# A change to a kernel

A Trainium2 kernel in raw Bass. Each change is traced through the code before it is run; then its result is given, and at the end why.

## The inputs

From the reference program:

~~~python
D_MODEL = 1024
BATCH = 1
SEQ = 512
DEPTH = 2
HEAD_DIM = 64
MLA_HEADS = 8
MLA_NOPE = 64
MLA_ROPE = 32
MLA_V = 64
MLA_Q_LORA = 384
MLA_KV_LORA = 256
ROPE_THETA = 10000.0
SWA_HEADS = 8
SWA_KV_HEADS = 2
SWA_WINDOW = 128
REL_BUCKETS = 32
REL_MAX_DIST = 128
FOX_HEADS = 16
D_FF = 4 * D_MODEL
D_PLE = 256
BLOCK_Q = 128
DN_ALPHA = (2 * DEPTH) ** 0.25
DN_BETA = (8 * DEPTH) ** -0.25
NORM_EPS = 1e-5
NEG_INF = -1e30
N_EVEN = (DEPTH + 1) // 2
N_ODD = DEPTH // 2
EVEN_SPLIT = (MLA_Q_LORA, MLA_KV_LORA, MLA_ROPE, SWA_HEADS * HEAD_DIM,
              SWA_KV_HEADS * HEAD_DIM, SWA_KV_HEADS * HEAD_DIM)
EVEN_IN = MLA_Q_LORA + MLA_KV_LORA + MLA_ROPE + (SWA_HEADS + 2 * SWA_KV_HEADS) * HEAD_DIM
EVEN_MIX = MLA_HEADS * MLA_V + SWA_HEADS * HEAD_DIM
ODD_SPLIT = (FOX_HEADS * HEAD_DIM, FOX_HEADS * HEAD_DIM, FOX_HEADS * HEAD_DIM, FOX_HEADS)
ODD_IN = 3 * FOX_HEADS * HEAD_DIM + FOX_HEADS
ODD_MIX = FOX_HEADS * HEAD_DIM
DEPTH_2 = 1
GLA_HEADS = 4
GLA_DK = 64
def setup_inputs(seed=0):
    out = dict(first_inputs(seed))
    for name, value in second_inputs(seed + 1).items():
        if name != "x":
            out[name + "_2"] = value
    return out
def setup_inputs(seed=0):
    import zlib
    import numpy as np
    out = dict(_drawn_inputs(seed))
    spreads = {}
    factors = {'ev_q_norm': 8.0,
     'ev_kv_norm': 8.0,
     'ev_sinks': 32.602,
     'ple_b_gate': 7.487,
     'b_gate_2': 8.0,
     'gla_norm_g_2': 7.882,
     'norm2_g_2': 4.797,
     'norm_f_g_2': 22.575,
     'rel_bias': 3.003}
    for name, (base, spread) in spreads.items():
        noise = np.random.default_rng([zlib.crc32(name.encode()), seed]).standard_normal(out[name].shape)
        drawn = base * np.exp(spread * noise) if base else spread * noise
        out[name] = __import__('jax').numpy.asarray(drawn.astype(out[name].dtype))
    for name, factor in factors.items():
        out[name] = (out[name] * factor).astype(out[name].dtype)
    return out
~~~

## The kernel

This version passes the check below. Parts that the changes do not touch are left out, as marked.

~~~python
from contextlib import ExitStack
import numpy as np
import concourse.bass as bass
from concourse import mybir
F32 = mybir.dt.float32
F32R = mybir.dt.float32r
ALU = mybir.AluOpType
ACT = mybir.ActivationFunctionType
P = 128
S = 512
T = S // P
D = 1024
KD = D // P
# ... lines 14 to 21 left out
HD = 64
MLA_H, SWA_H, FOX_H = 8, 8, 16
# ... lines 24 to 26 left out
BUCKETS, MAX_DIST, WINDOW = 32, 128, 128
D_FF, D_FF2 = 4096, 2816
HT_TILES = D_FF // P
PLE_K = 2
# ... lines 31 to 36 stand in the diff
          ("fox", 24), ("out1", 8), ("up1", 32), ("down1", 32), ("ple1", 10),
          ("gla", 24), ("out2", 8), ("ffn", 44), ("down2", 22)]
FIRST, CHUNKS = {}, 0
for _name, _n in STAGES:
# ... lines 41 to 44 left out
CAUSAL_S = [(0, 0), (2, 0), (0, 128), (1, 0)]
WINDOW_S = [(0, 0), (0, 128), (1, 0), (1, 256)]
# ... lines 47 to 87 left out
        self.engine, self.sem, self.n, self.extra = engine, sem, 0, 0
# ... lines 89 to 111 left out
def program(nc, d, out):
    ctx = ExitStack()
    with ctx:
        def sb(name, shape, dt=F32, at=ctx):
            return at.enter_context(nc.sbuf_tensor(name, shape, dt))
        def sem(name):
            return ctx.enter_context(nc.semaphore(name))
        X = sb("X", [P, T, D])
        XTH = sb("XTH", [P, KD, S], F32R)
        XTL = sb("XTL", [P, KD, S], F32R)
# ... lines 122 to 124 left out
        IDENT = sb("IDENT", [P, P])
        MASKROW = sb("MASKROW", [P, S])
        CHUNKTRI = sb("CHUNKTRI", [P, P])
        IDENT_R = sb("IDENT_R", [P, P], F32R)
        TRI_R = sb("TRI_R", [P, P], F32R)
        CHUNKTRI_R = sb("CHUNKTRI_R", [P, P], F32R)
# ... lines 131 to 136 stand in the diff
        ONE = sb("ONE", [P, 1])
        MV = sb("MV", [P, T, 2])
        STD = sb("STD", [P, T])
        RSTD = sb("RSTD", [P, T])
# ... lines 141 to 144 left out
        PS = ctx.enter_context(nc.psum_tensor("PS", [P, 8, S], F32))
        PSF = PS[:, :, :].rearrange("p b n -> p (b n)")
# ... lines 147 to 159 left out
        ROPET = sb("ROPET", [P, S], at=prepare)
        prepare.close()
        gates = ExitStack()
        STEPS = sb("STEPS", [P, 7 * P], at=gates)
# ... lines 164 to 170 stand in the diff
        LF = sb("LF", [P, T * RANK], at=gates)
        gates.close()
        attend = ExitStack()
        AQH = sb("AQH", [P, 2, S], F32R, at=attend)
# ... lines 175 to 181 left out
        first = ExitStack()
# ... lines 183 to 204 left out
        CC_ROWS = sb("CC_ROWS", [RANK, S], at=second)
        CTOK = sb("CTOK", [P, T, RANK], at=second)
# ... lines 207 to 215 left out
        YN = HT[:, 16:24, :].rearrange("p (t k) n -> p t (k n)", t=T)
# ... lines 217 to 225 left out
        third = ExitStack()
# ... lines 227 to 231 left out
        OT = sb("OT", [P, T, 512], at=third)
        CW = sb("CW", [P, T, 3], at=third)
        U = sb("U", [P, T, S + 2], at=third)
# ... lines 235 to 242 stand in the diff
        KK = sb("KK", [P, 2, S], at=third)
        QIH = sb("QIH", [P, 2, P], F32R, at=third)
        QIL = sb("QIL", [P, 2, P], F32R, at=third)
# ... lines 246 to 273 left out
        TWH = sb("TWH", [P, KD, P], F32R, at=narrow)
        TWL = sb("TWL", [P, KD, P], F32R, at=narrow)
# ... lines 276 to 279 left out
        def key_lo(h, n=1):
            return (XTH if h < T else XTL)[:, T + h % T:T + h % T + n, :]
# ... lines 282 to 344 left out
        gates_logit = sem("fgate_logits")
        gates_ln = sem("fgate_ln")
        gates_z = sem("fgate_z")
        gates_log = sem("fgate_log")
        gates_sum = sem("fgate_sums")
        gates_rows = sem("fgate_rows")
# ... lines 351 to 370 left out
        gla_small = sem("gla_small")
        gla_prep = sem("gla_prep")
# ... lines 373 to 404 left out
        def _(sp):
# ... lines 406 to 415 left out
            def load_row(h):
# ... lines 417 to 420 left out
                src = d["gate_rows"][h - FOX0:h - FOX0 + 1, :].to_broadcast([P, S])
                sp.dma_start(BC[:, h % 2, :], src).then_inc(bc_landed[h % 2], 16)
# ... lines 423 to 435 left out
        def _(pool):
# ... lines 437 to 449 left out
            def stage(hi, lo, src, done):
                own(pool.tensor_scalar(hi, src, 1.0, 1.0, ALU.mult, ALU.mult))
                pool.tensor_tensor(lo, src, hi.bitcast(F32), ALU.subtract).then_inc(done, 1)
# ... lines 453 to 471 left out
            for half, (here, done) in enumerate(((half_landed, half_lo), (landed[0], lo_split))):
# ... lines 473 to 476 left out
                pool.tensor_tensor(WL[:, 0, w], RW[:, 0, w], WH[:, 0, w].bitcast(F32),
                                   ALU.subtract).then_inc(done, 1)
# ... lines 479 to 549 left out
        def _(pe):
            def mm(o, a, b, start, stop):
                return pe.matmul(o, a, b, start=start, stop=stop)
# ... lines 553 to 559 left out
            def mm3(o, ah, al, bh, bl, start, stop):
                mm(o, ah, bh, start, False)
                mm(o, ah, bl, False, False)
                return mm(o, al, bh, False, stop)
# ... lines 564 to 594 left out
            def features(c, bank, r=0, freed=None, steps=None):
                columns, k_tiles = (0, P, 2 * P, 3 * P), KD
                for k in range(k_tiles):
                    cc, u = c + k // 2, UNIT * (k % 2)
                    if k % 2 == 0:
                        chunk(cc, r)
                    for m, col in enumerate(columns):
                        if freed is not None and k == 0:
                            pe.wait_ge(mix_out, freed + m + 1)
                        w = slice(u + col, u + col + P)
                        x = mm3(PS[:, bank + m, :], WH[:, cc % WS, w], WL[:, cc % WS, w],
                                XTH[:, k, :], XTL[:, k, :], k == 0, k == k_tiles - 1)
                    if k % 2:
                        x.then_inc(chunk_used, 1)
                        if steps:
                            for step, t in steps[k // 2]:
                                step(t)
# ... lines 612 to 672 left out
            def qk(h):
# ... lines 674 to 682 left out
                rows = slice(a, a + (96 if kind == "mla" else HD))
                for step, (i, _) in enumerate(block_order(kind)):
                    k0 = max(0, i - 1) * P if kind == "swa" else 0
                    n = (i + 1) * P - k0
                    bank, col = (WINDOW_S if kind == "swa" else CAUSAL_S)[i]
# ... lines 688 to 696 left out
                    elif step % 2:
                        for j, _ in CAUSAL_ORDER[step - 1:step + 1]:
                            bank, col = CAUSAL_S[j]
# ... lines 700 to 719 left out
            def pv(h):
                window = kind_of(h) == "swa"
                s, v, bank = h % 2, h // 2 % 2, 6 + h % 2
# ... lines 723 to 760 left out
            def turn_tile(b, t):
# ... lines 762 to 772 left out
                src = YN[:, t, :] if kind == "rms" else X[:, t, :]
# ... lines 774 to 811 left out
            def hidden(c, groups, g0):
                def one(g, r):
                    if g >= 2:
                        pe.wait_ge(relued, g0 + g - 1 + 2 * r)
                    features(c + 4 * g, 4 * (g % 2), 8 * r)
# ... lines 817 to 840 left out
            def embed_tile(c, layer, half, t):
# ... lines 842 to 848 left out
                for k in range(PLE_K):
                    w = slice(UNIT * k, UNIT * (k + 1))
                    x = mm3(PS[:, t, :], EH[:, k, ts], EL[:, k, ts],
# ... lines 852 to 856 left out
            def gate_half(c, b=None, freed=None):
                def one(k, t):
                    ts, w = slice(t * P, (t + 1) * P), slice(UNIT * (k % 2), UNIT * (k % 2 + 1))
                    cc = (c + k // 2) % WS
                    return mm3(PS[:, 4 + t, :], XTH[:, k, ts], XTL[:, k, ts], WH[:, cc, w], WL[:, cc, w],
# ... lines 862 to 898 left out
            def biases(n):
# ... lines 900 to 904 left out
                for e in range(2):
                    h = 2 * n + e
                    x = mm(PS[:, 6 + e, 0:3 * P], REL[:, h:h + 1].to_broadcast([BUCKETS + 1, P]),
# ... lines 908 to 912 left out
            def opening(k, a, b, first):
                u = UNIT * (k % 2)
                for t in range(T):
                    ts = slice(t * P, (t + 1) * P)
                    mm(PS[:, 4 + t, 0:Q_LORA], a[:, k, ts], b[:, k // 2, u:u + Q_LORA], first, False)
                w = slice(u + Q_LORA, u + UNIT)
                return mm(PS[:, 0, :], b[:, k // 2, w], a[:, k, :], first, False)
            for ks in ((0,), (1,), (2, 3)):
                for k in ks:
                    pe.wait_ge(xt_hi, (1, 2, 3, 3)[k])
                    pe.wait_ge(hi_split, (1, 2, 4, 4)[k])
                    opening(k, XTH, WH, k == 0)
                for k in ks:
# ... lines 926 to 929 left out
                    opening(k, XTH, WL, False)
                for k in ks:
                    pe.wait_ge(xt_ready, k + 1)
                    x = opening(k, XTL, WH, False)
                if k % 2:
                    x.then_inc(chunk_used, 1)
            for k in range(4, KD):
# ... lines 937 to 940 left out
                for t in range(T):
                    ts = slice(t * P, (t + 1) * P)
                    mm3(PS[:, 4 + t, 0:Q_LORA], XTH[:, k, ts], XTL[:, k, ts],
                        WH[:, cc % WS, u:u + Q_LORA], WL[:, cc % WS, u:u + Q_LORA], k == 0, k == KD - 1)
                w = slice(u + Q_LORA, u + UNIT)
                x = mm3(PS[:, 0, :], WH[:, cc % WS, w], WL[:, cc % WS, w], XTH[:, k, :], XTL[:, k, :],
# ... lines 947 to 950 left out
            for k in range(KD):
# ... lines 952 to 954 left out
                for t in range(T):
# ... lines 956 to 958 left out
                    mm3(PS[:, 1 + t, 0:384], XTH[:, k, ts], XTL[:, k, ts],
# ... lines 960 to 963 left out
                x = mm3(PS[:, 5, :], WH[:, cc % WS, w], WL[:, cc % WS, w], XTH[:, k, :], XTL[:, k, :],
# ... lines 965 to 969 left out
            def turn_latent(n):
                f = LATENTS[n]
                for t in range(T):
                    x = pe.transpose(PS[:, 2 + n, t * P:(t + 1) * P], CQ[:, t, f * P:(f + 1) * P], IDENT[:, :])
                x.then_inc(lat_turned, 1)
            for k in range(KD):
# ... lines 976 to 978 left out
                for m in (2, 0, 1, 3) if k == 0 else range(4):
# ... lines 980 to 984 left out
                    x = mm3(PS[:, (6 + m) % 8, :], WH[:, cc % WS, w], WL[:, cc % WS, w],
                            XTH[:, k, :], XTL[:, k, :], k == 0, k == KD - 1)
# ... lines 987 to 995 left out
            for k in range(2):
                for m in (2, 3, 0, 1):
# ... lines 998 to 1000 left out
                    x = mm3(PS[:, m, :], WH[:, FIRST["kn"] % WS, w], WL[:, FIRST["kn"] % WS, w],
# ... lines 1002 to 1006 left out
            def late_piece(n):
# ... lines 1008 to 1010 left out
                for m in range(4):
                    w = slice(u + P * m, u + P * (m + 1))
                    if n in (3, 4):
                        k, ts = n - 3, slice(P * m, P * (m + 1))
                        x = mm3(PS[:, m, :], CTH[:, 3 + k, ts], CTL[:, 3 + k, ts],
                                WH[:, cc % WS, u:u + UNIT], WL[:, cc % WS, u:u + UNIT], k == 0, k == 1)
                    else:
                        k = n if n < 3 else n - 5
                        x = mm3(PS[:, 4 + m, :], WH[:, cc % WS, w], WL[:, cc % WS, w],
# ... lines 1020 to 1045 left out
                hidden(FIRST[name_up], groups, g0)
                down(FIRST[name_down], k_tiles, groups, g0, k0)
            block_end(0, "out0", "up0", "down0", 8, 0, 32, 0)
            boundary(1, FIRST["ple0"], lambda t: embed_tile(FIRST["ple0"], 0, 0, t))
# ... lines 1050 to 1083 stand in the diff
            tokens(chunk0 + 16, 0)
            pe.wait_ge(evac, 10)
            def first_scores(h):
                pe.wait_ge(evac, E_FOX - 1)
                qk(h)
            tokens(chunk0 + 20, 4, steps=[[], [(first_scores, FOX0)], [(qk, FOX0 + 1)], []])
            attend(FOX0)
            block_end(3, "out1", "up1", "down1", 8, 8, 32, 32)
            boundary(4, FIRST["ple1"], lambda t: embed_tile(FIRST["ple1"], 1, 0, t))
            embedding(FIRST["ple1"], 1, 4)
            c = FIRST["gla"]
            boundary(5, c)
# ... lines 1096 to 1109 stand in the diff
            pe.wait_ge(gla_prep, 3)
            tokens(c + 8, 0)
            pe.wait_ge(evac, 14)
            pe.wait_ge(gla_prep, 4)
            for f in range(2):
                for t in range(T):
                    o = PS[:, 4 + f, t * P:(t + 1) * P]
                    mm(o, GLH[:, t, f * P:(f + 1) * P], CHUNKTRI_R[:, :], True, False)
                    x = mm(o, GLL[:, t, f * P:(f + 1) * P], CHUNKTRI_R[:, :], False, True)
            x.then_inc(gla_small, 1)
            def score(t):
# ... lines 1121 to 1125 left out
                for h in range(GLA_H):
                    rows, p = slice(DK * (h % 2), DK * (h % 2 + 1)), h // 2
                    mm3(PS[:, 4 + h % 2, P * p:P * (p + 1)], KIH[rows, p, :], KIL[rows, p, :],
                        QIH[rows, p, :], QIL[rows, p, :], True, True)
                if t == 0:
                    pe.wait_ge(gla_keys, 1)
                for p in range(2):
                    x = pe.transpose(PS[:, 5, P * (p + 2):P * (p + 3)], KK[:, p, t * P:(t + 1) * P], IDENT[:, :])
                x.then_inc(gla_scored, 1)
            def key_values(t):
# ... lines 1136 to 1138 left out
                for e in range(2):
                    rows = slice(GCH * e, GCH * (e + 1))
                    for p in range(2):
                        w = slice(2 * DV * p, 2 * DV * (p + 1))
                        x = mm3(PS[:, 6 + e, w], KTH[rows, P * p:P * (p + 1)], KTL[rows, P * p:P * (p + 1)],
                                VH[rows, t, w], VL[rows, t, w], True, True)
                x.then_inc(gla_kv, 1)
            def output(t):
                pe.wait_ge(gla_states, t + 1)
                pe.wait_ge(gla_parts, t + 1)
                for p in range(2):
                    w = slice(2 * DV * p, 2 * DV * (p + 1))
                    for e in range(2):
                        mm3(PS[:, 6, w], QEH[:, e, p, :], QEL[:, e, p, :],
                            STH[:, e, p, :], STL[:, e, p, :], e == 0, False)
                    for h in (2 * p, 2 * p + 1):
                        w = slice(DV * h, DV * (h + 1))
                        x = mm3(PS[:, 6, w], SMH[:, w], SML[:, w], VH[:, t, w], VL[:, t, w],
                                False, h % 2 == 1)
                x.then_inc(gla_out, 1)
            def turn_output(t):
# ... lines 1160 to 1164 left out
                for f in range(GLA_H):
                    x = pe.transpose(PS[:, turned_bank(t), f * P:(f + 1) * P], OT[:, t, f * P:(f + 1) * P], IDENT[:, :])
                x.then_inc(out_turned, 1)
            s, v, o, f = score, key_values, output, turn_output
            features(c + 12, 0, freed=0, steps=[[], [(s, 0)], [(v, 0)], [(o, 0), (s, 1)]])
            features(c + 16, 0, freed=4, steps=[[(v, 1)], [(o, 1), (s, 2)], [(f, 0), (v, 2)],
                                                [(o, 2), (s, 3)]])
            features(c + 20, 0, freed=8, steps=[[(f, 1), (v, 3)], [(o, 3)], [(f, 2)], []])
# ... lines 1173 to 1187 left out
            for k in (4, 5):
                pe.wait_ge(conv_lo, k - 3)
                wide(c + k, 0, XTH[:, k, :], XTL[:, k, :], False)
            pe.wait_ge(conv_lo, 4)
            wide_end(c + 6, *((XTH[:, k, :], XTL[:, k, :]) for k in (6, 7)))
# ... lines 1193 to 1196 left out
        def _(ve):
            own = Order(ve, ve_own)
            M, A, SUB, MAX, MIN = ALU.mult, ALU.add, ALU.subtract, ALU.max, ALU.min
            def spread(ap, n, at=1):
                shape = list(ap.shape)
                return ap.unsqueeze(at).to_broadcast(shape[:at] + [n] + shape[at:])
# ... lines 1203 to 1206 left out
            for k in range(2):
                ve.wait_ge(xt_hi, k + 1)
                ve.tensor_tensor(XTL[:, k, :], XS[:, k, :], XTH[:, k, :].bitcast(F32), SUB).then_inc(xt_ready, 1)
            for j in range(1, 4):
                w = slice(2 * j, 2 * j + 2)
# ... lines 1212 to 1217 stand in the diff
            ve.tensor_scalar(NSINK[:, :], SINK[:, :], -1.0, None, M).then_inc(consts_made, 1)
            ve.wait_ge(chunk_used, FIRST["ckv"])
            ve.tensor_copy(CQ[:, 0, 0:Q_LORA], PS[:, 4, 0:Q_LORA]).then_inc(bank_out, 1)
# ... lines 1221 to 1239 left out
            ve.tensor_tensor(ROT[HD:96, 2, :], ROT[HD:96, 0, :], ROT[HD:96, 1, :], A).then_inc(k_rotated, 1)
# ... lines 1241 to 1247 left out
            ve.tensor_tensor(CMV[:, :, 1], CMV[:, :, 0], CMV[:, :, 1], A).then_inc(lat_sq, 1)
# ... lines 1249 to 1254 left out
            for n, f in enumerate(LATENTS):
# ... lines 1256 to 1260 left out
                ve.scalar_tensor_tensor(CTL[:, f, :], PS[:, 2 + n, :], GAIN[:, f:f + 1],
                                        CTH[:, f, :].bitcast(F32), M, SUB).then_inc(lat_lo, 1)
            ve.wait_ge(k_turned_hi, 1)
            ve.tensor_tensor(key_lo(0)[HD:96, 0, :], ROT[HD:96, 2, :], KMH[HD:96, 0, :].bitcast(F32),
                             SUB).then_inc(k_turned_lo, 1)
            for e in range(2):
                ve.wait_ge(plain_out, 1 + e)
                for m in range(0, T, 2):
                    h = 2 * m + e
                    ve.tensor_tensor(key_lo(h, 3)[0:HD, 0::2, :], PS[HD * e:HD * (e + 1), m:m + 2, :],
                                     KMH[0:HD, h:h + 3:2, :].bitcast(F32), SUB).then_inc(keys_lo, 1)
# ... lines 1272 to 1274 left out
            def rope(h, n, done):
# ... lines 1276 to 1278 left out
                ve.scalar_tensor_tensor(QM[HD:96, hs, :], PS[HD:96, b, :], -MLA_SCALE, spread(rope_k, n),
                                        M, M).then_inc(done, 1)
                own.settled()
            def rope_sum(h, n):
                q = QM[HD:96, h:h + n, :]
                return ve.tensor_tensor(q, q, turned_part(h, n), A)
# ... lines 1285 to 1291 left out
            ve.tensor_tensor(AQL[0:96, 0, :], QM[0:96, 0, :], AQH[0:96, 0, :].bitcast(F32),
                             SUB).then_inc(first_staged, 1)
            rope_sum(2, 2).then_inc(queries_summed, 1)
            ve.wait_ge(queries_summed, 1)
            def sums(h):
                kind, s = kind_of(h), h % prob_slots(h)
                ve.wait_ge(expd, 4 * (h + 1))
                if kind == "swa":
                    ve.wait_ge(sunk, h - 7)
                    own(ve.tensor_tensor(SM[:, s, :], SM[:, s, :], ES[:, s, :], A))
                ve.reciprocal(SM[:, s, :], SM[:, s, :]).then_inc(summed, 1)
            def mask(h):
# ... lines 1304 to 1310 left out
                for i, in_bank in block_order(kind):
                    n = min(i + 1, 2) * P if kind == "swa" else (i + 1) * P
                    at = (WINDOW_AT if kind == "swa" else CAUSAL_AT)[i]
                    bank, col = (WINDOW_S if kind == "swa" else CAUSAL_S)[i]
# ... lines 1315 to 1323 left out
                    x = ve.tensor_tensor_reduce(out=probs(h)[:, at:at + n], in0=PS[:, bank, col:col + n],
                                                in1=other, scale=1.0, scalar=init, op0=A, op1=MIN,
                                                accum_out=MN[:, s, i:i + 1])
                    x.then_inc(masked, 1)
            def exp_bias(h):
                if h >= FOX0:
# ... lines 1330 to 1333 left out
                    own(ve.tensor_tensor(nb, mn, cq, SUB))
                    ve.tensor_tensor(nb, nb, cq, A).then_inc(biased, 1)
            def probs_lo(h):
                n = 896 if kind_of(h) == "swa" else 1280
                ve.wait_ge(pt_hi, h + 1)
                ve.tensor_tensor(PTL[:, h % 2, 0:n], PSF[:, turned_col(h):turned_col(h) + n],
                                 PTH[:, h % 2, 0:n].bitcast(F32), SUB).then_inc(pt_lo, 1)
            def out_lo(h):
                rows, tile = slice(HD * (h % 2), HD * (h % 2 + 1)), out_tile(h)
                ve.wait_ge(o_hi, h + 1)
                ve.tensor_tensor(XTL[rows, tile, :], PS[rows, 6 + h % 2, :],
                                 XTH[rows, tile, :].bitcast(F32), SUB).then_inc(o_lo, 1)
# ... lines 1346 to 1380 left out
            def affine(n, t):
# ... lines 1382 to 1386 left out
                ve.tensor_tensor(X[:, t, :], X[:, t, :], G[:, 1, :], A).then_inc(y_ready, 1)
            def boundary(b, end, embedding_layer=None):
                add, kind, n = BOUND[b]
                layer = kind == "layer"
                def residual(t):
                    if add:
# ... lines 1393 to 1397 left out
                        if layer:
                            sums = PSF[:, D * t:D * (t + 1)]
                            own(ve.scalar_tensor_tensor(sums, X[:, t, :], a, sums, M, A,
# ... lines 1401 to 1403 left out
                        else:
                            ve.scalar_tensor_tensor(X[:, t, :], X[:, t, :], a, PSF[:, D * t:D * (t + 1)],
                                                    M, A).then_inc(var_ready, 1)
# ... lines 1407 to 1410 left out
                def normed_tile(t):
                    x, scale_t, done = X[:, t, :], RSTD[:, t:t + 1], last_centred if t == T - 1 else centred
                    if layer:
                        ve.tensor_scalar(x, PSF[:, D * t:D * (t + 1)], MV[:, t, 0:1], scale_t,
                                         A, M).then_inc(done, 1)
                    elif b < 7:
                        ve.wait_ge(var_ready, 4 * n + t + 1)
                        ve.tensor_scalar(YN[:, t, :], x, scale_t, None, M).then_inc(done, 1)
# ... lines 1419 to 1424 left out
                if embedding_layer is not None:
                    ve.wait_ge(emb_hi, embedding_layer + 1)
                    ve.tensor_tensor(EL[:, :, :], ER[:, :, :], EH[:, :, :].bitcast(F32), SUB).then_inc(emb_ready, 1)
                def split(k, ts=slice(0, S)):
                    y = YT[:, k, ts]
                    if k == 0 and layer:
                        own(ve.tensor_scalar(y, y, GAINS[:, n, 0:1], BIASES[:, n, 0:1], M, A))
                    elif k == 0 and kind:
                        own(ve.tensor_scalar(y, y, GAINS[:, n, 0:1], None, M))
                    if k < SPLIT_K or not kind:
                        own(ve.tensor_copy(XTH[:, k, ts], y))
                    ve.tensor_tensor(XTL[:, k, ts], y, XTH[:, k, ts].bitcast(F32), SUB).then_inc(xt_ready, 1)
# ... lines 1437 to 1494 left out
            def gated_hidden(c, r0):
                def one(g, bank, r):
                    ve.wait_ge(gated, g + 1 + 2 * r)
                    h = HT[:, bass.ds(2 * g + 4 * r, 2), :]
                    ve.tensor_tensor(h, PS[:, bank + 2:bank + 4, :], GT[:, :, :], M).then_inc(relued, 1)
# ... lines 1500 to 1509 left out
            def split_tile(k, r=0):
                h = HT[:, k + 2 * r, :]
                own(ve.tensor_copy(HSH[:, k % 2, :], h))
                ve.tensor_tensor(HSL[:, k % 2, :], h, HSH[:, k % 2, :].bitcast(F32), SUB).then_inc(hs_ready, 1)
# ... lines 1514 to 1521 left out
            def add_embedding(t, w, n, layer, half):
                ve.wait_ge(emb_x, n + t + 1)
                if not half:
                    return ve.tensor_tensor(X[:, t, w], X[:, t, w], SG[:, t, :], A)
                ve.tensor_tensor(X[:, t, w], X[:, t, w], PS[:, t, :], A).then_inc(var_ready if layer else y_ready, 1)
# ... lines 1527 to 1531 left out
            def embedding(c, layer, b):
                for half in range(2):
                    w = slice(UNIT * half, UNIT * (half + 1))
                    n = 8 * layer + 4 * half
                    for t in range(T):
# ... lines 1537 to 1540 left out
                        ve.tensor_tensor(SG[:, t, :], PS[:, 4 + t, :], BG[:, w], A).then_inc(emb_z, 1)
# ... lines 1542 to 1562 left out
            boundary(0, FIRST["up0"])
            hidden(FIRST["up0"], 0)
            split_hidden(FIRST["down0"], 32)
# ... lines 1566 to 1583 stand in the diff
                                 spread(BF[:, :], T), A))
            ve.scalar_tensor_tensor(LA[:, :], LZ[:, :], -1.0, LZ[:, :], M, MAX).then_inc(gates_z, 1)
            ve.wait_ge(gates_ln, 1)
            ve.scalar_tensor_tensor(LF[:, :], LZ[:, :], 0.0, LA[:, :], MIN, SUB).then_inc(gates_log, 1)
            ve.wait_ge(chunk_used, c + 8)
# ... lines 1589 to 1594 stand in the diff
            ve.wait_ge(chunk_used, c + 16)
            ve.tensor_copy(KF[:, 4:8, :], PS[:, 4:8, :]).then_inc(evac, 1)
            ve.wait_ge(chunk_used, c + 20)
            ve.tensor_copy(VF[:, :, 0:UNIT], PS[:, 0:4, :]).then_inc(evac, 1)
# ... lines 1599 to 1608 left out
            pad_parts(TWH, TWL, TWR, gla_prep)
            ve.memset(QEH[:, :, :, :].bitcast(F32), 0.0)
            ve.memset(QEL[:, :, :, :].bitcast(F32), 0.0)
            ve.memset(ST[:, :, :], 0.0)
            ve.memset(U[:, :, 0:2], 0.0)
            own(ve.memset(PAT[:, :], 1.0))
            ve.wait_ge(chunk_used, c + 4)
# ... lines 1616 to 1622 stand in the diff
            own(ve.tensor_copy(gl, PSF[:, 0:T * 2 * P]))
            x = ve.scalar_tensor_tensor(ga, gl, -1.0, gl, M, MAX)
            x.then_inc(gla_prep, 1)
            ve.wait_ge(chunk_used, c + 8)
            own(ve.tensor_copy(VH[:, :, :], PS[:, 4:8, :]))
            ve.tensor_tensor(VL[:, :, :], PS[:, 4:8, :], VH[:, :, :].bitcast(F32), SUB).then_inc(evac, 1)
            ve.wait_ge(gla_act, 1)
            own(ve.scalar_tensor_tensor(gl, gl, 0.0, ga, MIN, SUB))
            own(ve.tensor_scalar(gl, gl, 1.0 / GATE_NORM, None, M))
            own(ve.tensor_copy(GLH[:, :, :], GL[:, :, :]))
            ve.tensor_tensor(GLL[:, :, :], GL[:, :, :], GLH[:, :, :].bitcast(F32), SUB).then_inc(gla_prep, 1)
            ve.wait_ge(gla_small, 3)
# ... lines 1635 to 1637 left out
            ve.tensor_tensor(by_chunk(KK[:, :, :]), ends.to_broadcast([P, 2, NCH, GCH]),
                             by_chunk(BT[:, :, :]), SUB).then_inc(gla_prep, 1)
            for n, (o, src) in enumerate(((QI, QG), (KI, KG))):
                ve.wait_ge(gla_act, n + 2)
                x = ve.tensor_tensor(o[:, :, :], o[:, :, :], src, M)
            own(x)
            def operands(t):
# ... lines 1645 to 1647 left out
                ve.tensor_tensor(KIL[:, :, :], KI[:, :, w], KIH[:, :, :].bitcast(F32), SUB)
                ve.tensor_tensor(QIL[:, :, :], QI[:, :, w], QIH[:, :, :].bitcast(F32), SUB).then_inc(gla_ops, 1)
            def cut_scores(t):
# ... lines 1651 to 1658 left out
                ve.tensor_tensor(KTL[:, :], PS[:, 5, 2 * P:4 * P], KTH[:, :].bitcast(F32), SUB)
                own.settled()
                ve.tensor_tensor(SML[:, :], SMF[:, :], SMH[:, :].bitcast(F32), SUB).then_inc(gla_cut, 1)
                if t < T - 1:
                    ve.wait_ge(gla_parts, t + 1)
            def states(t):
                ve.wait_ge(gla_kv, t + 1)
                for e in range(2):
                    own(ve.tensor_copy(STH[:, e, :, :], ST[:, :, :]))
                    x = ve.tensor_tensor(STL[:, e, :, :], ST[:, :, :], STH[:, e, :, :].bitcast(F32), SUB)
# ... lines 1669 to 1673 left out
                    for p in range(2):
                        for j in range(2):
                            rows, w = slice(DK * j, DK * (j + 1)), slice(DV * j, DV * (j + 1))
                            x = ve.scalar_tensor_tensor(
                                ST[rows, p, w], ST[rows, p, w], DEC[rows, p, 2 * t + e:2 * t + e + 1],
                                PS[rows, 6 + e, 2 * DV * p + DV * j:2 * DV * p + DV * (j + 1)], M, A)
                    own(x)
            def output_squares(t):
# ... lines 1682 to 1689 left out
                ve.tensor_tensor(OMV[:, :, 1], OMV[:, :, 0], OMV[:, :, 1], A).then_inc(out_sq, 1)
# ... lines 1691 to 1698 left out
            def output_lo(t):
                ve.wait_ge(gla_hi, t + 1)
                w = slice(t * P, (t + 1) * P)
                ve.tensor_tensor(OL[:, :, w], PS[:, turned_bank(t), :].rearrange("p (f n) -> p f n", f=4),
                                 OH[:, :, w].bitcast(F32), SUB).then_inc(out_cut, 1)
# ... lines 1704 to 1724 left out
            def conv_low(f):
                ve.wait_ge(conv_hi, f + 1)
                ve.tensor_tensor(XTL[:, 4 + f, :], CV[:, f, :], XTH[:, 4 + f, :].bitcast(F32), SUB).then_inc(conv_lo, 1)
            for f in range(T):
                ve.wait_ge(conv_scaled, f + 1)
                for j in (1, 2):
                    own(ve.scalar_tensor_tensor(CV[:, f, :], U[:, f, j:j + S], CW[:, f, j:j + 1],
                                                CV[:, f, :], M, A))
# ... lines 1733 to 1742 left out
        def _(act):
            own = Order(act, act_own)
            F = ACT
            def load(o, i, done):
                act.dma_start(o, i).then_inc(done, 16)
# ... lines 1748 to 1752 left out
            for k, here in enumerate((xs_half, xs_landed[0])):
                act.wait_ge(here, 16)
                act.copy(XTH[:, k, :], XS[:, k, :]).then_inc(xt_hi, 1)
            for j in range(1, 4):
                w = slice(2 * j, 2 * j + 2)
                act.wait_ge(xs_landed[j], 16)
                act.copy(XTH[:, w, :], XS[:, w, :]).then_inc(xt_hi, 1)
# ... lines 1760 to 1765 left out
            load(IDENT[:, :], d["ident"], const_landed)
# ... lines 1767 to 1793 left out
            spread_key(XTH[HD:96, T + 1:, :], key_lo(0)[HD:96, 0, :], T - 1)
            spread_key(XTL[HD:96, T:, :], key_lo(0)[HD:96, 0, :], T).then_inc(plain_out, 1)
# ... lines 1796 to 1802 left out
            def exps(h):
# ... lines 1804 to 1808 left out
                for done, (i, _) in enumerate(block_order(kind)):
                    if kind != "fox":
                        act.wait_ge(masked, 4 * h + done + 1)
# ... lines 1812 to 1823 left out
            def probs_hi(h):
# ... lines 1825 to 1828 left out
                act.copy(PTH[:, h % 2, 0:n], PSF[:, turned_col(h):turned_col(h) + n]).then_inc(pt_hi, 1)
            def out_hi(h):
                rows, tile = slice(HD * (h % 2), HD * (h % 2 + 1)), out_tile(h)
                act.wait_ge(o_ready, h + 1)
                act.copy(XTH[rows, tile, :], PS[rows, 6 + h % 2, :]).then_inc(o_hi, 1)
# ... lines 1834 to 1861 left out
            def boundary(b):
# ... lines 1863 to 1873 left out
                def copy_out(t, ks=slice(0, KD)):
                    act.wait_ge(x_turned, 4 * b + t + 1)
                    o = turned_at(b, t)
                    src = PSF[:, o:o + D].rearrange("p (k n) -> p k n", k=KD)
                    act.copy(YT[:, ks, t * P:(t + 1) * P], src[:, ks, :]).then_inc(yt_copied, 1)
                def features_ready(k, ts=slice(0, S)):
# ... lines 1880 to 1885 left out
                    if k >= SPLIT_K:
                        own(x)
                        x = act.copy(XTH[:, k, ts], y)
# ... lines 1889 to 1939 left out
            load(BF[:, :], d["b_forget"].to_broadcast([P, RANK]), fox_landed)
            load(STEPS[:, :], d["steps"], fox_landed)
            act.wait_ge(gates_z, 3)
            own(act.activation(LA[:, :], LA[:, :], F.Exp, scale=-1.0))
            act.activation(LA[:, :], LA[:, :], F.Ln, bias=1.0).then_inc(gates_ln, 1)
            act.wait_ge(gates_rows, 1)
            act.dma_start(d["gate_rows"], CC_ROWS[:, :]).then_inc(rows_stored, 16)
# ... lines 1947 to 1958 left out
            load(WG[:, :], d["w_gate_up"], gla_const)
            load(CW[:, :, :], d["conv_w"], gla_const)
            load(GN[:, :], d["gla_gain"].to_broadcast([P, DV]), gla_const)
            act.wait_ge(gla_prep, 3)
# ... lines 1963 to 1967 left out
            act.wait_ge(gla_prep, 5)
# ... lines 1969 to 2019 left out
            for f in range(T):
                act.wait_ge(conv_done, f + 1)
                act.copy(XTH[:, 4 + f, :], CV[:, f, :]).then_inc(conv_hi, 1)
            boundary(6)
            vectors(7)
            def gate(g, bank, r):
# ... lines 2026 to 2028 left out
                act.activation(GT[:, :, :], PS[:, bank:bank + 2, :], F.Silu).then_inc(gated, 1)
# ... lines 2030 to 2034 left out
def units(w):
    r, n = w.shape
# ... lines 2037 to 2041 left out
def stream_of(i):
    w = i["ev_w_in"][0]
    c_q, c_kv, k_r, q_s, k_s, v_s = np.split(w, np.cumsum([Q_LORA, KV_LORA, ROPE, 512, P]), axis=1)
    swap = lambda v: np.concatenate([v[..., ROPE // 2:], v[..., :ROPE // 2]], -1)
    pairs = lambda v, ax: np.take(v, [j for p in range(4) for j in (p, p + 4)], axis=ax)
    q_s = pairs(q_s.reshape(D, SWA_H, HD), 1).reshape(D, 512)
    pad = np.zeros((D, 64), w.dtype)
    parts = [by_group(np.concatenate([c_q, k_s], 1)),
             by_group(np.concatenate([c_kv, v_s, k_r, swap(k_r), pad], 1)), by_group(q_s)]
    uq = i["ev_w_uq"][0].reshape(Q_LORA, MLA_H, HD + ROPE)
    uq = np.concatenate([uq, swap(uq[..., HD:])], -1).reshape(Q_LORA, MLA_H * P)
# ... lines 2053 to 2056 left out
    wo = np.concatenate([wo[:512], pairs(wo[512:].reshape(SWA_H, HD, D), 0).reshape(512, D)], 0)
# ... lines 2058 to 2068 left out
    parts += [by_group(np.concatenate([w[:, :1536], w[:, 2064:], w[:, 1552:2064]], 1)), by_row(i["w_out_2"][0])]
    gate, up = (i[n][0].reshape(D, D_FF2 // 256, 256) for n in ("w_ffn_gate_2", "w_ffn_up_2"))
    parts += [by_group(np.concatenate([gate, up], 2).reshape(D, 2 * D_FF2)), by_row(i["w_ffn_down_2"][0])]
    s = np.concatenate(parts, 0)
    return np.ascontiguousarray(s.reshape(CHUNKS, 2, P, UNIT).transpose(0, 2, 1, 3).reshape(CHUNKS, P, CHUNK))
def shape_constants():
    f = np.float32
    p, j = np.arange(P)[:, None], np.arange(P)[None, :]
    maskrow = np.zeros((P, S), f)
    maskrow[:, S - P:] = np.where(j > p, f(BIG), f(0))
    chunktri = ((p <= j) & (p // GCH == j // GCH)).astype(f)
    steps = (np.arange(7 * P)[None, :] - 3 * P >= p).astype(f)
    inv = (1.0 / (10000.0 ** (np.arange(0, ROPE, 2, dtype=f) / ROPE))).astype(f)
    ang = inv[:, None] * np.arange(S, dtype=f)[None, :]
    rope = np.zeros((P, S), f)
    rope[64:96] = np.tile(np.cos(ang), (2, 1))
    rope[96:128] = np.concatenate([-np.sin(ang), np.sin(ang)])
# ... lines 2086 to 2091 left out
    onehot = np.zeros((BUCKETS + 1, 3 * P), f)
    onehot[bucket[inside], np.nonzero(inside)[0]] = 1
    onehot[BUCKETS, ~inside] = 1
    return {"ident": np.eye(P, dtype=f), "maskrow": maskrow, "chunktri": chunktri, "steps": steps,
            "rope": rope, "onehot": onehot}
def kernel(**inputs):
# ... lines 2098 to 2101 left out
    tiled = lambda w: np.ascontiguousarray(w.reshape(-1, P, w.shape[-1]).transpose(1, 0, 2))
    arrays = dict(shape_constants())
    arrays["stream"] = stream_of(i)
    arrays["x"] = tiled(i["x"][0])
    arrays["xt"] = tiled(i["x"][0].T)
    arrays["pt"] = np.stack([tiled(i["p"][layer, 0].T) for layer in range(DEPTH)])
    arrays["rel"] = np.concatenate([i["rel_bias"], np.full((1, SWA_H), -BIG, f)])
    arrays["sinks"] = i["ev_sinks"]
    arrays["gains"] = np.ascontiguousarray(
        np.concatenate([i["ev_q_norm"][0], i["ev_kv_norm"][0]]).reshape(5, P).T)
    arrays["gain_rows"] = np.stack([i["ln1_g"][0], i["ln2_g"][0], i["ln1_g"][1], i["ln2_g"][1],
                                    i["norm1_g_2"][0], i["norm2_g_2"][0], i["norm_f_g_2"]])
    arrays["bias_vecs"] = np.stack([i["ln1_b"][0], i["ln2_b"][0], i["ln1_b"][1], i["ln2_b"][1]])
    by_feature = lambda v: np.ascontiguousarray(v.reshape(-1, KD, P).transpose(2, 0, 1))
    arrays["gain_cols"] = by_feature(arrays["gain_rows"])
    arrays["bias_cols"] = by_feature(arrays["bias_vecs"])
    arrays["gate_bias"] = i["ple_b_gate"]
# ... lines 2119 to 2125 stand in the diff
    d = {n: nc.dram_tensor(n, a.shape, F32, kind="ExternalInput").ap() for n, a in arrays.items()}
    rows = nc.dram_tensor("bias_rows", (P, SWA_H, 3 * P), F32, kind="Internal").ap()
    d["bias_rows"] = rows
    pitch = SWA_H * 3 * P
    d["bias_skew"] = bass.AP(tensor=rows.tensor, offset=P - 1,
                             ap=[[pitch - 1, P], [3 * P, SWA_H], [1, 2 * P]])
    d["gate_rows"] = nc.dram_tensor("gate_rows", (RANK, S), F32, kind="Internal").ap()
    out = nc.dram_tensor("out", (P, T, D), F32, kind="ExternalOutput").ap()
    program(nc, d, out)
    r = run_bass_kernel_spmd(nc, [arrays], core_ids=[0])
    return np.ascontiguousarray(r.results[0]["out"].transpose(1, 0, 2)).reshape(1, S, D)
~~~

## The check

Each version is built for the chip and then run in the instruction-level simulator with its race detector on. The run must end, and the outputs must be finite and agree with the reference within bounds. A version can fail by a data race, a semaphore race, a deadlock, NaN or inf, wrong values, a read of memory that it has not written, or a refusal by the build. The simulator fills memory that was never written with NaN and refuses most reads of bytes that still belong to an earlier tile.

## Change 1, to the kernel above

~~~diff
--- before.py
+++ after.py
@@ -31,6 +31,7 @@
 GLA_H, DK, DV, GCH = 4, 64, 128, 64
 NCH = S // GCH
 RANK = 16
+LO_AT = 32
 GATE_NORM = 16.0
 STAGES = [("cq", 4), ("ckv", 4), ("qs", 4), ("kn", 1), ("uq", 3), ("vm", 1), ("out0", 8),
           ("up0", 32), ("down0", 32), ("ple0", 10),
@@ -131,6 +132,7 @@
         IDLE = sb("IDLE", [P, P], F32R)
         ZERO = sb("ZERO", [P, P], F32R)
         SPARE = sb("SPARE", [P, 64])
+        FOLD = sb("FOLD", [P, 64])
         EPS = sb("EPS", [P, 2])
         GAINS = sb("GAINS", [P, 7, KD])
         BIASES = sb("BIASES", [P, 4, KD])
@@ -164,7 +166,7 @@
         SWR = sb("SWR", [P, KD, RANK], at=gates)
         SWH = sb("SWH", [P, KD, P], F32R, at=gates)
         SWL = sb("SWL", [P, KD, P], F32R, at=gates)
-        ZT = sb("ZT", [RANK, S], at=gates)
+        ZT = sb("ZT", [LO_AT + RANK, S], at=gates)
         BF = sb("BF", [P, RANK], at=gates)
         LZ = sb("LZ", [P, T * RANK], at=gates)
         LA = sb("LA", [P, T * RANK], at=gates)
@@ -235,8 +237,8 @@
         _pad = sb("PAD_U", [P, 40], at=third)
         CV = sb("CV", [P, T, S], at=third)
         TWR = sb("TWR", [P, KD, RANK], at=third)
-        PAT = sb("PAT", [32, S], at=third)
-        WG = sb("WG", [RANK + 1, 2 * P], at=third)
+        PAT = sb("PAT", [LO_AT + RANK, S], at=third)
+        WG = sb("WG", [LO_AT + RANK, 2 * P], at=third)
         BT = sb("BT", [P, 2, S], at=third)
         QI = sb("QI", [P, 2, S], at=third)
         KI = sb("KI", [P, 2, S], at=third)
@@ -1050,34 +1052,37 @@
             embedding(FIRST["ple0"], 0, 1)
             chunk0 = FIRST["fox"]
             boundary(2, chunk0)
+            def narrow_products(bank, both, high):
+                for k in range(KD):
+                    mm(PS[:, bank, :], both[:, k, :], XTH[:, k, :], k == 0, False)
+                    x = mm(PS[:, bank, :], high[:, k, :], XTL[:, k, :], False, k == KD - 1)
+                return x
             def forget_logits(_):
                 pe.wait_ge(evac, 7)
                 pe.wait_ge(gates_z, 1)
-                for k in range(KD):
-                    x = mm3(PS[:, 0, :], SWH[:, k, :], SWL[:, k, :], XTH[:, k, :], XTL[:, k, :],
-                            k == 0, k == KD - 1)
-                x.then_inc(gates_logit, 1)
+                narrow_products(0, SWH, SWL).then_inc(gates_logit, 1)
             def turn_logits(_):
                 pe.wait_ge(gates_z, 2)
                 for t in range(T):
-                    x = pe.transpose(PS[:, 1, RANK * t:RANK * (t + 1)], ZT[:, t * P:(t + 1) * P],
-                                     IDENT[0:RANK, 0:RANK])
+                    x = mm(PS[:, 1, RANK * t:RANK * (t + 1)], ZT[:, t * P:(t + 1) * P],
+                           FOLD[0:LO_AT + RANK, 0:RANK], True, True)
                 x.then_inc(gates_logit, 1)
             def forget_sums(_):
                 pe.wait_ge(evac, 8)
                 pe.wait_ge(gates_log, 1)
                 for t in range(T):
-                    mm(PS[0:RANK, 4, t * P:], LF[:, RANK * t:RANK * (t + 1)],
-                       STEPS[:, 3 * P:3 * P + S - t * P], t == 0, t == T - 1)
-                for u in range(T):
-                    for t in range(u + 1):
-                        x = mm(PS[:, 5, RANK * u:RANK * (u + 1)],
-                               STEPS[:, 3 * P + (u - t) * P:3 * P + (u - t + 1) * P],
-                               LF[:, RANK * t:RANK * (t + 1)], t == 0, t == u)
+                    x = mm(PS[0:RANK, 4, t * P:], LF[:, RANK * t:RANK * (t + 1)],
+                           STEPS[:, 3 * P:3 * P + S - t * P], t == 0, t == T - 1)
+                x.then_inc(gates_sum, 1)
+            def turn_sums(_):
+                pe.wait_ge(gates_rows, 1)
+                for t in range(T):
+                    x = pe.transpose(PS[:, 5, RANK * t:RANK * (t + 1)], CC_ROWS[:, t * P:(t + 1) * P],
+                                     IDENT[0:RANK, 0:RANK])
                 x.then_inc(gates_sum, 1)
             features(chunk0 + 4, 4, steps=[[], [(forget_logits, 0)], [(turn_logits, 0)], []])
             pe.wait_ge(gates_z, 3)
-            features(chunk0 + 8, 0, steps=[[], [(forget_sums, 0)], [], []])
+            features(chunk0 + 8, 0, steps=[[], [(forget_sums, 0)], [(turn_sums, 0)], []])
             pe.wait_ge(gates_rows, 2)
             features(chunk0 + 12, 4)
             pe.wait_ge(evac, 9)
@@ -1096,14 +1101,11 @@
             def low_rank(_):
                 pe.wait_ge(evac, 13)
                 pe.wait_ge(gla_prep, 1)
-                for k in range(KD):
-                    x = mm3(PS[:, 2, :], TWH[:, k, :], TWL[:, k, :], XTH[:, k, :], XTL[:, k, :],
-                            k == 0, k == KD - 1)
-                x.then_inc(gla_small, 1)
+                narrow_products(2, TWH, TWL).then_inc(gla_small, 1)
             def gates(_):
                 pe.wait_ge(gla_prep, 2)
                 for t in range(T):
-                    x = mm(PSF[:, 2 * P * t:2 * P * (t + 1)], PAT[0:RANK + 1, t * P:(t + 1) * P],
+                    x = mm(PSF[:, 2 * P * t:2 * P * (t + 1)], PAT[:, t * P:(t + 1) * P],
                            WG[:, :], True, True)
                 x.then_inc(gla_small, 1)
             tokens(c + 4, 4, steps=[[], [(low_rank, 0)], [(gates, 0)], []])
@@ -1212,6 +1214,7 @@
                 ve.wait_ge(xt_hi, j + 2)
                 ve.tensor_tensor(XTL[:, w, :], XS[:, w, :], XTH[:, w, :].bitcast(F32), SUB).then_inc(xt_ready, 2)
             ve.wait_ge(const_landed, CONST_ALL)
+            ve.tensor_tensor(FOLD[:, 0:RANK], IDENT[:, 0:RANK], IDENT[:, LO_AT:LO_AT + RANK], A)
             ve.tensor_copy(IDENT_R[:, :], IDENT[:, :])
             ve.tensor_copy(TRI_R[:, :], TRI)
             ve.tensor_copy(CHUNKTRI_R[:, :], CHUNKTRI[:, :])
@@ -1566,18 +1569,20 @@
             boundary(1, FIRST["ple0"], 0)
             embedding(FIRST["ple0"], 0, 1)
             boundary(2, 0)
-            def pad_parts(hi, lo, src, done):
-                for v in (hi, lo):
-                    ve.memset(v[:, :, RANK:].bitcast(F32), 0.0)
-                own(ve.tensor_copy(hi[:, :, 0:RANK], src[:, :, :]))
-                ve.tensor_tensor(lo[:, :, 0:RANK], src[:, :, :], hi[:, :, 0:RANK].bitcast(F32), SUB).then_inc(done, 1)
+            def pad_parts(both, high, src, done):
+                ve.memset(high[:, :, RANK:].bitcast(F32), 0.0)
+                own(ve.memset(both[:, :, RANK:].bitcast(F32), 0.0))
+                ve.tensor_copy(both[:, :, 0:RANK], src[:, :, :])
+                own(ve.tensor_copy(high[:, :, 0:RANK], src[:, :, :]))
+                ve.tensor_tensor(both[:, :, LO_AT:LO_AT + RANK], src[:, :, :], high[:, :, 0:RANK].bitcast(F32),
+                                 SUB).then_inc(done, 1)
             ve.wait_ge(fox_landed, 48)
             pad_parts(SWH, SWL, SWR, gates_z)
             c = FIRST["fox"]
             ve.wait_ge(chunk_used, c + 4)
             ve.tensor_scalar(QF[:, 0:4, :], PS[:, 0:4, :], -HD ** -0.5, None, M).then_inc(evac, 1)
             ve.wait_ge(gates_logit, 1)
-            ve.tensor_copy(ZT[:, :], PS[0:RANK, 0, :]).then_inc(gates_z, 1)
+            ve.tensor_copy(ZT[:, :], PS[0:LO_AT + RANK, 0, :]).then_inc(gates_z, 1)
             ve.wait_ge(gates_logit, 2)
             lz = LZ[:, :].rearrange("p (t h) -> p t h", t=T)
             own(ve.tensor_tensor(lz, PS[:, 1, 0:T * RANK].rearrange("p (t h) -> p t h", t=T),
@@ -1589,6 +1594,7 @@
             ve.tensor_scalar(QF[:, 4:8, :], PS[:, 4:8, :], -HD ** -0.5, None, M).then_inc(evac, 1)
             ve.wait_ge(gates_sum, 1)
             ve.tensor_copy(CC_ROWS[:, :], PS[0:RANK, 4, :]).then_inc(gates_rows, 1)
+            ve.wait_ge(gates_sum, 2)
             ve.tensor_copy(CTOK[:, :, :].rearrange("p t h -> p (t h)"), PS[:, 5, 0:T * RANK]).then_inc(gates_rows, 1)
             ve.wait_ge(chunk_used, c + 12)
             ve.tensor_copy(KF[:, 0:4, :], PS[:, 0:4, :]).then_inc(evac, 1)
@@ -1616,7 +1622,8 @@
             ve.tensor_scalar(QG[:, :, :], PS[:, 0:2, :], DK ** -0.5, None, M)
             ve.tensor_copy(KG[:, :, :], PS[:, 2:4, :]).then_inc(evac, 1)
             ve.wait_ge(gla_small, 1)
-            ve.tensor_copy(PAT[0:RANK, :], PS[0:RANK, 2, :]).then_inc(gla_prep, 1)
+            ve.tensor_copy(PAT[0:RANK, :], PS[0:RANK, 2, :])
+            ve.tensor_copy(PAT[LO_AT:, :], PS[LO_AT:LO_AT + RANK, 2, :]).then_inc(gla_prep, 1)
             ve.wait_ge(gla_small, 2)
             gl = GL[:, :, :].rearrange("p t n -> p (t n)")
             ga = GA[:, :, :].rearrange("p t n -> p (t n)")
@@ -2119,7 +2126,8 @@
     arrays["w_forget"] = tiled(i["od_w_in"][0][:, 3 * D:])
     arrays["b_forget"] = i["od_b_f"]
     arrays["w_gate"] = tiled(i["w_in_2"][0][:, 1536:1552])
-    arrays["w_gate_up"] = np.concatenate([i["w_gate_up_2"][0], i["b_gate_2"]])
+    w = i["w_gate_up_2"][0]
+    arrays["w_gate_up"] = np.concatenate([w, i["b_gate_2"], np.zeros((LO_AT - RANK - 1, w.shape[1]), f), w])
     arrays["conv_w"] = np.ascontiguousarray(i["conv_w_2"][0].reshape(3, T, P).transpose(2, 1, 0))
     arrays["gla_gain"] = i["gla_norm_g_2"]
     nc = bacc.Bacc("TRN2", target_bir_lowering=False, num_devices=1)
~~~

### Trace

1. The hunks in order.
- `LO_AT = 32` is added.
- New SBUF tensor `FOLD` [128, 64], fp32.
- `ZT` grows to [48, 512].
- `PAT` grows to [48, 512] and `WG` to [48, 256].
- PE: `narrow_products` issues two matmuls per k instead of three, into bank 0. `turn_logits` becomes a matmul of `ZT` against `FOLD` into bank 1. `forget_sums` keeps only bank 4. New `turn_sums` transposes `CC_ROWS` into bank 5. `gates_sum` now counts to 2.
- PE: `low_rank` uses `narrow_products` in bank 2; `gates` contracts over 48 rows of `PAT` and `WG`.
- DVE: one add writes `FOLD[:, 0:16]` from `IDENT`.
- DVE: `pad_parts` is rewritten; the `ZT` copy takes 48 partitions.
- DVE: `wait_ge(gates_sum, 2)` before the `CTOK` copy.
- DVE: two copies into `PAT`.
- Host: `w_gate_up` becomes 48 rows.

2. Arithmetic of `narrow_products`. `both` holds hi in columns 0:16, lo in 32:48 and zeros elsewhere; `high` holds hi in 0:16 and zeros. The stationary column is the output partition, so partitions 0:16 receive hi·XTH + hi·XTL and partitions 32:48 receive lo·XTH. These are the three terms of `mm3`. `start` is true at k = 0 on the first matmul only, and `stop` on the second matmul at k = 7. All 128 partitions of the bank are written, so the 48-partition read finds written bytes, with zeros in 16:32.

3. `pad_parts` on DVE, five instructions: (a) memset `high[:, :, 16:]`, no increment; (b) memset `both[:, :, 16:]`, under `own`; (c) copy into `both[:, :, 0:16]`, no increment; (d) copy into `high[:, :, 0:16]`, under `own`; (e) subtract into `both[:, :, 32:48]`, incrementing `done`. Does (e) overwrite (b) unordered? (b) is under `own`; the body of `Order` is left out, but every printed use places it on an instruction whose bytes a later one on that engine touches. Does (e) read `high` early? (d) is under `own` in the same way. (a), (c) and (d) touch columns disjoint from their unsynchronised neighbours. PE reads (a) and (c) after `gates_z >= 1`, raised by (e). The Trainium skill, "PSUM — Partial Sum Buffer", states that the VectorE queue is strict FIFO and that an engine-attached increment fires on completion; (e) also stands behind the `own` on (d), which follows both. The outputs of (c), (d) and (e) are F32R writes by DVE, of the form the old (hi, lo) lines had.

4. `FOLD`. Row p gets `IDENT[p, j] + IDENT[p, 32 + j]`, so rows 0:16 and 32:48 are identities and rows 16:32 are zero. It follows `ve.wait_ge(const_landed, CONST_ALL)`, which covers `load(IDENT..., const_landed)`. Both inputs start at partition 0, so the quadrant hang and the start-partition refusal do not apply. Its neighbours write `IDENT_R`, `TRI_R` and `CHUNKTRI_R`, other tensors. PE reads only columns 0:16, all written, after `gates_z >= 2`, far behind on the same DVE queue and after many `own` points. Columns 16:64 are never written and never read.

5. `turn_logits`. lhsT `ZT[:, 128t:128t+128]` is [48, 128], rhs is [48, 16], both fp32 and from partition 0; the output is [128, 16] at columns 0, 16, 32, 48 of bank 1. Result: `ZT[j, m] + ZT[32 + j, m]`, token-major, the full logit. Each matmul has `start` true; clearing the bank's bits leaves earlier columns' data, and nothing accumulates. `gates_z` runs 1 (pad), 2 (`ZT` copy), 3 (`LA`), unchanged.

6. `forget_sums` and `turn_sums`. Is there a cycle? PE: in `features(chunk0 + 8, 0, ...)`, after k = 3 `forget_sums` waits `evac >= 8` and `gates_log >= 1`, writes bank 4, and raises `gates_sum` to 1. DVE has waited `chunk_used >= c + 8`, already met, and read banks 4:8 into `QF` (`evac` 8). It then waits `gates_sum >= 1`, copies `CC_ROWS`, and raises `gates_rows` to 1. After k = 5 PE waits `gates_rows >= 1`, transposes four blocks, and raises `gates_sum` to 2. DVE copies `CTOK`, `gates_rows` 2, and PE's `wait_ge(gates_rows, 2)` passes before banks 4:8 are reused. DVE's wait on `c + 12` comes after both. No cycle forms. `gates_sum` and `gates_rows` each keep one incrementing engine, in order, so each of their wait values has one meaning.

7. Banks there. `features` uses banks 0:4. DVE reads bank 4 between `gates_sum` 1 and `gates_rows` 1, when PE touches neither 4 nor 5. Bank 5's earlier reader, the `QF` copy, is covered by `evac >= 8`. The removed loop carried no wait. The transpose input is [16, 128] with a [16, 16] identity, giving [128, 16] fp32: `CTOK[p, t, h] = CC_ROWS[h, 128t + p]`, the same cumulative sum as the removed matmuls gave.

8. `CC_ROWS` gains a reader. It is allocated `at=second`, after `gates.close()`, so it may share bytes with tensors of `gates`. PE and the ACT store both only read it, after `gates_rows >= 1`. Could a later write reach it before the transposes end? DVE's later writes follow `gates_sum >= 2`. For a later phase reusing those bytes, the lines are left out; the transposes finish before `gates_rows` reaches 2.

9. Does the layout shift? More partitions cost no bytes per partition: `ZT` and `PAT` stay 2048 bytes, `WG` 1024. `FOLD` adds 256 bytes ahead of all phase-scoped tensors, moving them together. The total cannot be formed; the allocations are partly left out.

10. `PAT`. `own(ve.memset(PAT[:, :], 1.0))` now covers 48 rows. The two copies overwrite rows 0:16 and 32:48, disjoint, starting at partitions 0 and 32 on both sides. The first carries no increment; `gla_prep` reaches 2 on the second, behind it in the FIFO queue. Rows 16:32 stay 1.0. `WG` rows: 0:16 `w`, 16 bias, 17:32 fifteen zero rows, 32:48 `w`; 16 + 1 + 15 + 16 = 48 matches the DMA destination. The product is hi·w + bias + lo·w. The name `f` is used by the printed `arrays["rel"]` line earlier in `kernel`. Both copies read bank 2 before `gates` overwrites banks 0:2, and `gla_small`, `gla_prep` and `gla_const` keep their counts.

11. Weighing. No printed line gives a fault on every schedule. Possible but unshown: the 256 bytes of `FOLD` exceeding SBUF, then the unincremented DVE writes (a), (c) and the first `PAT` copy being counted unordered against PE. The riskiest new access is PE reading `CC_ROWS` and writing bank 5, closed by `pe.wait_ge(gates_rows, 1)` and `ve.wait_ge(gates_sum, 2)`. The version should pass.

Verdict before the run: it passes the check (chance of passing: 80 in 100).

### Result

The version passed the check. It also gave the right result on a Trainium2 chip.

## Why change 1 passed

A near version failed with a data race:

~~~text
PsumBankConflict: PSUM bank conflict (core 0): PE WRITE(PS) and the earlier PE WRITE(PS) both use PSUM bank 1, partitions 0-31, and nothing orders them: the earlier instruction is PE instruction #3367 and engine PE is only synchronized with PE instructions through #3342. PSUM collision: two Tensor Engine matmuls from different row tiles (stationary operands at SBUF partitions 0 and 32, tiling mode 32x128) write the same PSUM bank quadrant (partitions 0-127 and 0-127) without ordering. The PE array runs different row tiles of one tiling mode concurrently; on trn2 this is NRT error 1004 (PSUM_COLLISION) at 4 or more fp32 columns per matmul and silently wrong sums at 1-2 columns.
[cut]
~~~

From that version to this one:

~~~diff
--- before.py
+++ after.py
@@ -133,4 +133,5 @@
         ZERO = sb("ZERO", [P, P], F32R)
         SPARE = sb("SPARE", [P, 64])
+        FOLD = sb("FOLD", [P, 64])
         EPS = sb("EPS", [P, 2])
         GAINS = sb("GAINS", [P, 7, KD])
@@ -1064,8 +1065,6 @@
                 pe.wait_ge(gates_z, 2)
                 for t in range(T):
-                    for first, a in ((True, 0), (False, LO_AT)):
-                        rows = slice(a, a + RANK)
-                        x = mm(PS[:, 1, RANK * t:RANK * (t + 1)], ZT[rows, t * P:(t + 1) * P],
-                               IDENT[rows, rows], first, not first)
+                    x = mm(PS[:, 1, RANK * t:RANK * (t + 1)], ZT[:, t * P:(t + 1) * P],
+                           FOLD[0:LO_AT + RANK, 0:RANK], True, True)
                 x.then_inc(gates_logit, 1)
             def forget_sums(_):
@@ -1216,4 +1215,5 @@
                 ve.tensor_tensor(XTL[:, w, :], XS[:, w, :], XTH[:, w, :].bitcast(F32), SUB).then_inc(xt_ready, 2)
             ve.wait_ge(const_landed, CONST_ALL)
+            ve.tensor_tensor(FOLD[:, 0:RANK], IDENT[:, 0:RANK], IDENT[:, LO_AT:LO_AT + RANK], A)
             ve.tensor_copy(IDENT_R[:, :], IDENT[:, :])
             ve.tensor_copy(TRI_R[:, :], TRI)
~~~

The weakest place is `turn_logits`, which must add the two halves of `ZT` (partitions 0:16 and 32:48) while turning them token-major into bank 1.

The near version did this with two matmuls per block, `ZT[rows, t * P:(t + 1) * P]` against `IDENT[rows, rows]` for `a` = 0 and `LO_AT`. Their stationary operands start at partitions 0 and 32, both write the same 16 columns of bank 1, and no wait stands between them. The message names that case: row tiles at partitions 0 and 32, tiling mode 32x128, bank 1. It numbers only the earlier instruction, #3367, and the printed code carries no instruction numbers; the match rests on the bank, the start partitions and the tiling mode.

The rule comes from the message and from the Trainium skill, "PSUM — Partial Sum Buffer": matmuls from different row tiles of one tiling mode run concurrently and may not write one bank quadrant unsynchronised. By both, 16 fp32 columns would raise error 1004 on a chip (not run).

The passing version moves the sum into the contraction. `FOLD[0:LO_AT + RANK, 0:RANK]` holds identities in rows 0:16 and 32:48 and zeros in 16:32, so one matmul over 48 rows, starting at partition 0, gives each block. All four use the same row tile, where program order suffices. `gates` uses the same device, with `w` repeated in `WG`. The chip run confirmed the result.

The trace in hindsight. Steps 4 and 5 decided it: `FOLD` is correct and each `turn_logits` matmul takes 48 rows from partition 0. Step 5 noted the start partition but never asked the row-tile question, the one the near version failed on.

Step 3 rested on the left-out body of `Order`, step 8 on left-out allocations and later phases, step 9 on a total that could not be formed. The pass settles the doubts of step 11: the 256 bytes of `FOLD` fit, and the unincremented DVE writes in `pad_parts` and the first `PAT` copy were not reported as unordered against PE.

To carry over. When a change splits a contraction over operand slices of 32 rows or fewer that start at different partitions (0 and 32), check whether those matmuls write the same PSUM bank quadrant with no wait between them; PE program order does not cover different row tiles of one tiling mode. One matmul from a single start partition over all the rows uses one row tile, so the hazard does not arise.
